# A change to a kernel

A Trainium2 kernel in raw Bass. Each change is traced through the code before it is run; then its result is given, and at the end why.

## The inputs

From the reference program:

~~~python
D_MODEL = 1024
BATCH = 1
SEQ = 512
DEPTH = 2
DEC_BATCH = 1
DEC_SEQ = 64
PAST_LEN = 512
CHUNK = 64
N_A_LAYERS = DEPTH // 2
N_B_LAYERS = DEPTH - N_A_LAYERS
M_HEADS = 8
M_DV = D_MODEL // M_HEADS
M_DK = M_DV // 2
M_IN = 2 * M_HEADS * M_DK + 2 * D_MODEL + 2 * M_HEADS
A_HEADS = 8
A_DH = D_MODEL // (2 * A_HEADS)
N_BUCKETS = 32
MAX_DISTANCE = 128
Q_BLOCK = 128
D_FF = -(-8 * D_MODEL // (3 * 256)) * 256
EPS = 1e-6
NEG_BIG = -1e30
kernel_name = 'yoco_mlstm_diffattn_stream_step'
_drawn_inputs = setup_inputs
def setup_inputs(seed: int = 0) -> dict:
    key = jax.random.key(seed)
    ks = jax.random.split(key, 40)
    def nrm(k, shape, scale):
        return jax.random.normal(k, shape, jnp.float32) * scale
    def gain(k, shape):
        return 1.0 + nrm(k, shape, 0.02)
    fan = D_MODEL ** -0.5
    b_in = nrm(ks[12], (N_A_LAYERS, M_HEADS), 0.1)
    b_f = jnp.linspace(3.0, 6.0, M_HEADS, dtype=jnp.float32)[None, :] + nrm(ks[13], (N_A_LAYERS, M_HEADS), 0.1)
    return {
        'x_prompt': nrm(ks[0], (BATCH, SEQ, D_MODEL), 1.0),
        'x_sample': nrm(ks[1], (DEC_BATCH, DEC_SEQ, D_MODEL), 1.0),
        'c_prompt': nrm(ks[2], (BATCH, D_MODEL), 1.0),
        'c_sample': nrm(ks[3], (DEC_BATCH, D_MODEL), 1.0),
        'state_mlstm_C': nrm(ks[4], (N_A_LAYERS, DEC_BATCH, M_HEADS, M_DK, M_DV), 0.1),
        'state_mlstm_n': nrm(ks[5], (N_A_LAYERS, DEC_BATCH, M_HEADS, M_DK), 0.1),
        'state_mlstm_m': jax.random.uniform(ks[6], (N_A_LAYERS, DEC_BATCH, M_HEADS), jnp.float32, 0.0, 2.0),
        'cache_k': nrm(ks[7], (DEC_BATCH, PAST_LEN, A_HEADS, 2, A_DH), 1.0),
        'cache_v': nrm(ks[8], (DEC_BATCH, PAST_LEN, A_HEADS, 2 * A_DH), 1.0),
        'ada_w': nrm(ks[9], (DEPTH, D_MODEL, 6 * D_MODEL), 0.5 * fan),
        'ada_b': nrm(ks[10], (DEPTH, 6 * D_MODEL), 0.02),
        'norm_g': gain(ks[11], (DEPTH, 2, D_MODEL)),
        'mlstm_w_in': nrm(ks[14], (N_A_LAYERS, D_MODEL, M_IN), fan),
        'mlstm_b_gates': jnp.concatenate([b_in, b_f], axis=-1),
        'mlstm_head_g': gain(ks[15], (N_A_LAYERS, M_HEADS, M_DV)),
        'mlstm_w_out': nrm(ks[16], (N_A_LAYERS, D_MODEL, D_MODEL), fan),
        'kv_norm_g': gain(ks[17], (D_MODEL,)),
        'w_k': nrm(ks[18], (D_MODEL, D_MODEL), fan),
        'w_v': nrm(ks[19], (D_MODEL, D_MODEL), fan),
        'k_norm_g': gain(ks[20], (A_DH,)),
        'attn_w_q': nrm(ks[21], (N_B_LAYERS, D_MODEL, D_MODEL), fan),
        'q_norm_g': gain(ks[22], (N_B_LAYERS, A_DH)),
        'attn_lambda': nrm(ks[23], (N_B_LAYERS, 4, A_DH), 0.1),
        'attn_head_g': gain(ks[24], (N_B_LAYERS, 2 * A_DH)),
        'attn_w_o': nrm(ks[25], (N_B_LAYERS, D_MODEL, D_MODEL), fan),
        'rel_bias': nrm(ks[26], (N_BUCKETS, A_HEADS), 0.5),
        'ffn_w_gate': nrm(ks[27], (DEPTH, D_MODEL, D_FF), fan),
        'ffn_w_up': nrm(ks[28], (DEPTH, D_MODEL, D_FF), fan),
        'ffn_w_down': nrm(ks[29], (DEPTH, D_FF, D_MODEL), D_FF ** -0.5),
    }
def setup_inputs(seed=0):
    import zlib
    import numpy as np
    out = dict(_drawn_inputs(seed))
    spreads = {}
    factors = {'mlstm_head_g': 8.0,
     'kv_norm_g': 2.85,
     'k_norm_g': 2.943,
     'q_norm_g': 8.0,
     'attn_head_g': 99.202,
     'cache_v': 35.438}
    for name, (base, spread) in spreads.items():
        noise = np.random.default_rng([zlib.crc32(name.encode()), seed]).standard_normal(out[name].shape)
        drawn = base * np.exp(spread * noise) if base else spread * noise
        out[name] = __import__('jax').numpy.asarray(drawn.astype(out[name].dtype))
    for name, factor in factors.items():
        out[name] = (out[name] * factor).astype(out[name].dtype)
    return out
~~~

## The kernel

This version passes the check below. Parts that the changes do not touch are left out, as marked.

~~~python
import math
from contextlib import ExitStack
import numpy as np
import concourse.bass as bass
from concourse import mybir
F32 = mybir.dt.float32
F32R = mybir.dt.float32r
ALU = mybir.AluOpType
ACT = mybir.ActivationFunctionType
AX = mybir.AxisListType
P = 128
D = 1024
KT = D // P
TP, TS = 512, 64
T = TP + TS
HT = T // 2
# ... lines 17 to 23 left out
FH = FT // 2
# ... lines 25 to 32 left out
FFN_HALF = 2 * FH + KT
U_AK = U_FFN0 + 2 * FFN_HALF
U_AQ0, U_AV, U_AQ, U_AO = U_AK + 8, U_AK + 10, U_AK + 16, U_AK + 24
U_FFN1 = U_AK + 32
def down_units():
    return [f + hf * FFN_HALF + 2 * FH for f in (U_FFN0, U_FFN1) for hf in range(2)]
# ... lines 39 to 52 left out
A_IN, A_HN, A_FFN0, A_KV, A_Q, A_O, A_FFN1 = range(7)
BUF = [0, 1, 0, 1, 0, 0, 1]
# ... lines 55 to 68 left out
    def wait(self, but=0):
# ... lines 70 to 82 left out
def build(nc, x_in, cond, consts, small, oh_line, table, w_stream, w_down, ada_w, c0n_in, kcache, vcache,
          line_dram, y_out, cp_out, cs_out, m_out, k_out, vp_out, vs_out):
    with ExitStack() as ctx:
        sem = lambda name: ctx.enter_context(nc.semaphore(name))
# ... lines 87 to 190 left out
        def head_part(part, h, c0=0, c1=T):
            return (early_hi, early_lo)[part][h][:, c0:c1] if h < 4 else act[BUF[A_O]][part][:, h, c0:c1]
# ... lines 193 to 205 left out
        evac = [sem(f"evac{s}") for s in range(2)]
# ... lines 207 to 210 left out
        lo_ready = [sem(f"lo_ready{a}") for a in range(7)]
        waited = sem("waited")
        dve_step, act_step, pool_step = sem("dve_step"), sem("act_step"), sem("pool_step")
# ... lines 214 to 239 left out
        y_stored = sem("y_stored")
        mix_sum, mix_hi_ready, mix_lo_ready = sem("mix_sum"), sem("mix_hi_ready"), sem("mix_lo_ready")
        sum_ready, ring_hi, ring_lo, ring_used, last_done, first_kept, block_sum, block_read = (
            sem(n) for n in ("sum_ready", "ring_hi", "ring_lo", "ring_used", "last_done", "first_kept", "block_sum", "block_read"))
# ... lines 244 to 248 left out
        def product_used(eng, hf, g):
# ... lines 250 to 252 left out
            else:
                eng.wait_ge(unit_done, U_FFN1 + hf * FFN_HALF + 2 * FH + 2 * n + 2)
        def ring_free(eng, hf, g):
            if g >= 4:
                product_used(eng, hf, g - 4)
            else:
                eng.wait_ge(unit_done, U_FFN1 + hf * FFN_HALF + 2 * FH - (g < 2))
# ... lines 260 to 288 left out
        def wait_evac(eng, u0, i=0):
            if u0 // 2 > 0:
                eng.wait_ge(evac[u0 % 2], i + u0 // 2)
        def separate(eng):
            eng.sem_inc(waited, 1)
        @block.sync
        def _(sp):
# ... lines 296 to 420 left out
            for h in range(1, H):
                load_unit(U_AQ + 2 + h) if h < H - 2 else load_out(h - (H - 2))
                load_head(h)
                if h == 1:
                    sp.wait_ge(evac[1], (U_AQ + 2) // 2)
# ... lines 426 to 432 left out
            for hf in range(2):
                f, d = U_FFN1 + hf * FFN_HALF, U_FFN1 + hf * FFN_HALF + 2 * FH
# ... lines 435 to 445 left out
        def _(pool):
# ... lines 447 to 478 left out
            for h in range(-1, H):
# ... lines 480 to 483 left out
                if h >= 1:
# ... lines 485 to 487 left out
                    if 2 <= h <= 5:
                        pool.wait_ge(lo_ready[A_O], (0, 0, 1, 1, 3, 4)[h])
# ... lines 490 to 503 left out
            def sum_blocks(hf, n):
                d = U_FFN1 + hf * FFN_HALF + 2 * FH + 2 * n
# ... lines 506 to 523 left out
            for hf in range(2):
                f = U_FFN1 + hf * FFN_HALF
# ... lines 526 to 534 left out
        def _(pe):
            mm = pe.matmul
            def project(u0, i, parts, nk=KT, shift=0, ready=None, bank=None, k0=0, k1=None, weights=None):
                s = u0 % 2
                weights = weights or w_parts[s]
                b = 2 * s if bank is None else bank
                if k0 == 0:
                    pe.wait_ge(lo_split, i * 2 + (u0 + 1))
                    wait_evac(pe, u0, i)
                for k in range(k0, nk if k1 is None else k1):
                    if ready:
                        pe.wait_ge(ready[0], ready[1] + k)
                    for n, (wp, ap) in enumerate(SPLIT3):
                        for half in range(2):
                            n_cols = HT + 2 * (half and shift)
                            last = mm(psum[:, b + half, 0:n_cols], weights[wp][:, k, :],
                                      parts[ap][:, k, half * HT:half * HT + n_cols],
                                      start=(k == 0 and n == 0), stop=(k == nk - 1 and n == 2))
                if k1 is None:
                    last.then_inc(unit_done, 1)
# ... lines 555 to 568 left out
            def project_values(u0, a, tails, ada0=None, between=None, free=None, banks=(range(TT), range(TT))):
                parts = act[BUF[a]]
# ... lines 571 to 609 left out
            def first_step(k):
                if k == 0:
                    pe.wait_ge(line_done, 2)
                for u in range(2):
                    project(u, 0, act[0], ready=(lo_ready[A_IN], 1), k0=k, k1=k + 1 if k < KT - 1 else None)
# ... lines 615 to 629 left out
            project(U_Q + 1, 0, act[0], weights=w_q1)
            modulate(0)
            for p in range(1, 4):
                project(U_Q + 2 * p, 0, act[0])
                project(U_Q + 2 * p + 1, 0, act[0])
# ... lines 635 to 647 left out
            def turn_keys(tt):
# ... lines 649 to 651 left out
                if tt == 0:
                    pe.wait_ge(wexp_ready, 1)
                    pe.wait_ge(evac[0], 5)
                    pe.wait_ge(evac[1], 4)
# ... lines 656 to 706 left out
            for h in range(H):
# ... lines 708 to 710 left out
                if h >= 1:
                    pe.wait_ge(evac[(U_O + h - 1) % 2], (U_O + h - 1) // 2 + 1)
                project(U_O + h, 0, act[0], bank=0, k1=6)
                if h >= 1:
                    core_turn(h - 1)
                project(U_O + h, 0, act[0], bank=0, k0=6)
# ... lines 717 to 719 left out
                    pe.wait_ge(mod_ready, 1)
                if h % 2 == 1:
                    modulate(8 + h // 2)
                core_values(h)
            project(U_OUT, 0, act[1], ready=(lo_ready[A_HN], 1), k1=5)
            core_turn(H - 1)
            project(U_OUT, 0, act[1], ready=(lo_ready[A_HN], 1), k0=5, k1=KT - 1)
            project(U_OUT + 1, 0, act[1], k1=2)
            project(U_OUT, 0, act[1], ready=(lo_ready[A_HN], 1), k0=KT - 1)
            project(U_OUT + 1, 0, act[1], k0=2)
            pe.wait_ge(mod_ready, 2)
            modulate(12)
            for p in range(1, 4):
                project(U_OUT + 2 * p, 0, act[1])
                project(U_OUT + 2 * p + 1, 0, act[1])
                modulate(12 + p)
            def mixed(j, ap, k):
                even, odd = 2 * k, 2 * k + 1
                return (hid[ap][:, even, 0:HT],
                        hid[ap][:, odd, 0:HT],
                        hid[0][:, even, HT:T] if ap else mix_hi[:, 2, k],
                        hid[1][:, even, HT:T] if ap else mix_hi[:, 3, k],
                        (mix_lo if ap else mix_hi)[:, 0, k],
                        (mix_lo if ap else mix_hi)[:, 1, k],
                        hid[ap][:, odd, HT:T])[j]
            def out_pair(hf, n):
                d, tiles = U_FFN1 + hf * FFN_HALF + 2 * FH + 2 * n, FH * (2 + hf)
                b0, b1, b2 = ((4, 5, 6), (7, 0, 1))[n % 2]
                read = 32 * hf + 8 * n
                def product(j, bank, stop=True):
                    g = 7 * n + j
                    pe.wait_ge(ring_lo, 28 * hf + g + 1)
                    for k in range(MK):
                        for i, (wp, ap) in enumerate(SPLIT3):
                            last = mm(psum[:, bank, 0:HT], w_ring[:, (g + 2) % 4, wp, k, :], mixed(j, ap, k),
                                      start=(k == 0 and i == 0), stop=(stop and k == MK - 1 and i == 2))
                    return last
                def last_tile(j, half, bank, start=False):
                    for i, (wp, ap) in enumerate(SPLIT3):
                        last = mm(psum[:, bank, 0:HT], w_last[j][:, wp, :], hid[ap][:, 2 * MK, half * HT:(half + 1) * HT],
                                  start=(start and i == 0), stop=(i == 2))
                    return last
                if n >= 2:
                    pe.wait_ge(block_read, read - 16 + 8)
                elif n == 1:
                    pe.wait_ge(evac[0], (d - 3) // 2 + 1)
                if n == 0:
                    pe.wait_ge(hid_ready, tiles + 2 * MK - 1)
                product(0, b0).then_inc(ring_used, 1)
                if n == 0:
                    pe.wait_ge(hid_ready, tiles + 2 * MK)
                product(1, b1, stop=False).then_inc(ring_used, 1)
                if n == 0:
                    pe.wait_ge(mix_lo_ready, 2 * MK * (hf + 1))
                product(2, b2, stop=False).then_inc(ring_used, 1)
                if n == 0:
                    pe.wait_ge(hid_ready, tiles + FH)
                pe.wait_ge(lo_split, d + 1)
                last_tile(0, 0, b1)
                pe.wait_ge(lo_split, d + 2)
                last_tile(1, 0, b2)
                if n >= 1:
                    pe.wait_ge(block_read, read - 8 + 3)
                last_tile(1, 1, 3, start=True).then_inc(last_done, 1)
                pe.wait_ge(first_kept, 4 * hf + n + 1)
                product(3, b0).then_inc(ring_used, 1)
                pe.wait_ge(block_read, read + 1)
                product(4, b1).then_inc(ring_used, 1)
                pe.wait_ge(block_read, read + 2)
                product(5, b2).then_inc(ring_used, 1)
                pe.wait_ge(block_read, read + 4)
                product(6, b0, stop=False)
                last_tile(0, 1, b0).then_inc(unit_done, 2)
# ... lines 793 to 804 stand in the diff
                    loop(pe, FH - 1, hidden_pair)
                    for n in range(KT // 2):
                        out_pair(hf, n)
            def ffn(u0, a, norm, hid0):
                for hf in range(2):
                    f = u0 + hf * FFN_HALF
                    project(f, 0, act[BUF[a]], shift=1, ready=(lo_ready[a], 2) if hf == 0 else None)
                    if hf == 0:
                        pe.wait_ge(vn_ready, H)
                        norm_sums(norm)
                    project(f + 1, 0, act[BUF[a]], shift=1)
                    if hf == 1:
                        modulate_four(6)
                    def hidden_four(i):
                        for j in range(4):
                            project(f + 2 + j, i * 2, act[BUF[a]], shift=1)
                        modulate_four(7 * hf, i)
                    loop(pe, (FH - 1) // 2, hidden_four)
                    d = f + 2 * FH
                    project(d, 0, hid, nk=FH, ready=(hid_ready, hid0 + FH * hf + 1))
                    project(d + 1, 0, hid, nk=FH)
                    if hf == 0:
                        modulate_four(5)
                    def down_pair(i):
                        project(d + 2, i, hid, nk=FH)
                        project(d + 3, i, hid, nk=FH)
                    loop(pe, KT // 2 - 1, down_pair)
            ffn(U_FFN0, A_FFN0, N_FFN0, 0)
            def head_sums(c0, i=0):
                pe.wait_ge(ksq_ready, i * 2 + (c0 + 1))
                if c0 > 0:
                    pe.wait_ge(ky_ready, i * 2 + c0)
                    pe.wait_ge(kz_ready, i * 2 + c0)
                else:
                    pe.wait_ge(rstd_ready, 3)
                for half in range(2):
                    last = mm(psum[:, 6 + half, 0:HT], cst[:, C_BLK:C_BLK + P], ksq[:, half * HT:(half + 1) * HT],
                              start=True, stop=True)
                last.then_inc(kms_ready, 1)
            def att_scores(g):
                h, qt = divmod(g, 5)
                if qt == 0:
                    pe.wait_ge(stream_in[h % 2], 80 * (h // 2 + 1))
                    pe.wait_ge(k_ready, H + h + 1)
                if g >= 2:
                    pe.wait_ge(scored, g - 1)
                elif g == 0:
                    wait_evac(pe, U_AV + 4)
                else:
                    pe.wait_ge(v_tail, 4)
                b = 2 * ((g + 1) % 2)
                if qt < 4:
                    nk = (qt + 1) * P
                    for c in range(2):
                        r = slice(DK * c, DK * c + DK)
                        last = mm(psum[:, b + c, 0:nk], q_sb[r, h % 2, qt * P:(qt + 1) * P], kt_sb[h][r, 0:nk], start=True, stop=True)
                else:
                    for c in range(2):
                        r = slice(DK * c, DK * c + DK)
                        q = q_sb[r, h % 2, TP:T]
                        mm(psum[r, b, 0:HT], q, kc_sb[h % 2][r, 0:HT], start=True, stop=True)
                        mm(psum[r, b + 1, 0:PAST - HT], q, kc_sb[h % 2][r, HT:PAST], start=True, stop=True)
                        last = mm(psum[r, b + 1, PAST - HT:HT], q, kt_sb[h][r, TP:T], start=True, stop=True)
                last.then_inc(sc_mm, 1)
            project(U_AK, 0, act[1], ready=(lo_ready[A_KV], 1))
            pe.wait_ge(ms_read, 2)
            pe.wait_ge(y0_ready, 2)
            pe.wait_ge(mod_ready, 4)
            norm_sums(N_KV)
            for tt in range(TT):
                t0 = min(tt * P, T - P)
                last = mm(psum[:, 4, tt:tt + 1], tmp[:, 1, t0:t0 + P], cst[:, C_MEAN:C_MEAN + 1], start=True, stop=True)
            last.then_inc(ms_ready, 1)
            project(U_AK + 1, 0, act[1])
            head_sums(0)
            def key_pair(i):
                project(U_AK + 2, i, act[1])
                head_sums(1, i)
                project(U_AK + 3, i, act[1])
                head_sums(2, i)
            loop(pe, 3, key_pair)
            project(U_AQ0, 0, act[0], shift=1, ready=(lo_ready[A_Q], 2))
            head_sums(H - 1)
            project(U_AQ0 + 1, 0, act[0], shift=1)
# ... lines 889 to 981 left out
            def out_part(f):
# ... lines 983 to 985 left out
                if f == 0:
                    pe.wait_ge(evac[(U_AQ + 7) % 2], (U_AQ + 7) // 2 + 1)
                    pe.wait_ge(lo_ready[A_O], 4)
# ... lines 989 to 1052 left out
            for k in range(4):
                pe.wait_ge(lo_ready[A_O], 5 + k)
# ... lines 1055 to 1067 left out
        def _(sa):
# ... lines 1069 to 1082 left out
            def shift_hi(a, c):
                af(act[BUF[a]][0][:, :, T:TW], mod[:, c * KT:(c + 1) * KT, :], ACT.Copy).then_inc(hi_ready[a], 1)
            def scaled_hi(a, scale, m0, i=0):
                m = i * 2 + m0
                for g, c0, c1 in grp:
                    last = af(act[BUF[a]][0][:, m, c0:c1], x[:, m, c0:c1], ACT.Copy, scale=scale(m, g))
# ... lines 1089 to 1094 left out
            for tile, k0, k1 in ((cs_tiles[0], 0, 4), (cs_tiles[1], 4, 7), (cs_tiles[2], 7, 8)):
                af(tile[:, :, 0:2], cs_in[:, k0:k1, :], ACT.Silu).then_inc(silu_ready, 1)
# ... lines 1097 to 1112 left out
            af(as2(row(R_F)), psum[32:32 + H, 0:2, 0:HT], ACT.Identity,
               bias=sml[32:32 + H, S_BG:S_BG + 1]).then_inc(evac[0], 1)
# ... lines 1115 to 1119 left out
            for m in range(8):
                u = U_Q + m
                sa.wait_ge(unit_done, u + 1)
                af(as2(qk[:, m, :]), halves(2 * (u % 2)), ACT.Copy, scale=1.0 if m < 4 else DK ** -0.5).then_inc(evac[u % 2], 1)
# ... lines 1124 to 1133 left out
            def mixer_values(nh):
                sa.wait_ge(unit_done, U_V + 4 * nh + 4)
                for tt in (0, 1, 4) if nh == 0 else (4, 0, 1):
# ... lines 1137 to 1139 left out
                    if tt == 1:
                        last.then_inc(evac[0], 2)
# ... lines 1142 to 1176 left out
            for h in range(H + 1):
# ... lines 1178 to 1188 left out
                if h < H:
                    u = U_O + h
                    sa.wait_ge(unit_done, u + 1)
                    af(as2(sg[:, h % 2, :]), halves(0), ACT.Sigmoid).then_inc(evac[u % 2], 1)
# ... lines 1193 to 1202 left out
            def feed(u0, norm, feeds, ready=None):
                def pair(i):
                    for j in range(2):
                        if ready:
                            sa.wait_ge(ready, i * 2 + (j + 1))
                        else:
                            sa.wait_ge(evac[(u0 + j) % 2], i + ((u0 + j) // 2 + 1))
# ... lines 1210 to 1215 left out
            def hidden(c0, u0):
                def tile(i, first=False):
                    sa.wait_ge(evac[1], i + (u0 // 2 + 1))
# ... lines 1219 to 1228 left out
            def ring_part(hf, g):
                n, j = divmod(g, 7)
                d, name = U_FFN1 + hf * FFN_HALF + 2 * FH + 2 * n, PRODUCTS[j]
# ... lines 1232 to 1238 left out
            def hidden_mixed(hf):
                c0, u0 = FH * (2 + hf), U_FFN1 + hf * FFN_HALF
                def tile(i, odd, between=()):
                    sa.wait_ge(evac[1], i + (u0 // 2 + 1))
# ... lines 1243 to 1261 left out
                for g in range(7 * (KT // 2)):
                    n, j = divmod(g, 7)
                    if j == 0:
# ... lines 1265 to 1267 left out
                        else:
                            sa.wait_ge(block_read, 32 * hf + 8 * n - 4)
# ... lines 1270 to 1274 left out
            feed(U_OUT, N_FFN0, [(A_FFN0, gain_of(1))])
            norm_guess(N_FFN0)
            hidden(0, U_FFN0)
            sa.wait_ge(unit_done, U_FFN0 + FFN_HALF)
            hidden(FH, U_FFN0 + FFN_HALF)
            sa.wait_ge(mod_ready, 4)
            shift_hi(A_Q, LAYER)
            feed(U_FFN0 + FFN_HALF + 2 * FH, N_KV, [(A_KV, kv_gain), (A_Q, gain_of(2))])
            def kq_square(c, u):
                s = u % 2
                kq = kf[:, c % 2, :]
                sa.wait_ge(evac[s], u // 2 + 1)
# ... lines 1287 to 1304 left out
            def att_values_out(nh):
                sa.wait_ge(unit_done, U_AV + 4 * nh + 4)
                for tt in (0, 1, 4):
# ... lines 1308 to 1310 left out
                    if tt == 1:
                        last.then_inc(evac[0], 2)
# ... lines 1313 to 1350 left out
                    sa.wait_ge(ov_ready, h)
                af(tmp[:, 5, TP:T], psum[:, 4, 448:512], ACT.Copy)
            def out_prompt(h):
                af(tmp[:, 5, 0:TP], psum[:, 5, :], ACT.Copy).then_inc(o_out, 1)
                sa.wait_ge(o_out, h + 1)
                if h >= 1:
                    sa.wait_ge(oms_ready, h)
                af(tmp[:, 0, :], tmp[:, 5, :], ACT.Square).then_inc(osq_ready, 1)
            def z_sample(h):
                sa.wait_ge(oms_ready, h + 1)
                if h >= 1:
                    sa.wait_ge(ov_ready, h)
                af(tmp[:, 1, TP:T], psum[:, 4, 448:512], ACT.Identity, bias=EPSC, scale=D / P)
            def z_prompt(h):
                af(tmp[:, 1, 0:TP], psum[:, 6, :], ACT.Identity, bias=EPSC, scale=D / P).then_inc(oz_ready, 1)
            def head_guess(h):
                sa.wait_ge(oz_ready, h + 1)
                steps(af(tmp[:, 2, :], tmp[:, 1, :], ACT.Ln))
                steps.wait()
                af(tmp[:, 2, :], tmp[:, 2, :], ACT.Exp, scale=-0.5).then_inc(oy_ready, 1)
            def head_hi(h):
                if h == 0:
                    sa.wait_ge(kv_stored, 192)
                elif h == 1:
                    sa.wait_ge(av_done, 20)
                elif h == 4:
                    sa.wait_ge(unit_done, U_AO)
                sa.wait_ge(ov_ready, h + 1)
                af(head_part(0, h), o_place[h][:, :], ACT.Copy, scale=ahg).then_inc(hi_ready[A_O], 1)
            sa.preload_act_table_set("natural_log_exp_and_others")
            hi_at = {(2, 2): 0, (4, 3): 1, (4, 4): 2, (5, 2): 3, (6, 2): 4, (7, 2): 5}
            for g in range(5 * H):
                p, s = divmod(g, 5)
                queries, out = 1 <= p < H - 1, p >= 1
                if g >= 2:
                    att_by_key(g - 2)
                late = p >= H - 2
                if s == 1 and queries and not late:
                    query_z(p + 1)
                elif s == 2 and out:
                    out_sample(p - 1)
                elif s == 3 and out and not late:
                    z_sample(p - 1)
                att_exp(g)
                if s == 1 and queries and late:
                    query_z(p + 1)
                elif s == 3 and late:
                    z_sample(p - 1)
                if s == 0 and p >= 1 and queries:
                    kq_square(H + p + 1, U_AQ + p + 1)
                elif s == 1 and queries:
                    query_guess(p + 1)
                elif s == 2 and out:
                    out_prompt(p - 1)
                elif s == 3 and out:
                    z_prompt(p - 1)
                elif s == 4 and out:
                    head_guess(p - 1)
                if (p, s) in hi_at:
                    head_hi(hi_at[p, s])
            att_by_key(5 * H - 2)
            att_by_key(5 * H - 1)
            out_sample(H - 1)
            out_prompt(H - 1)
            head_hi(H - 2)
            z_sample(H - 1)
            z_prompt(H - 1)
            head_guess(H - 1)
            head_hi(H - 1)
            shift_hi(A_FFN1, LAYER + SH_B)
            feed(U_AO, N_FFN1, [(A_FFN1, gain_of(3))], ready=o_x)
            norm_guess(N_FFN1)
            sa.wait_ge(kv_stored, 192)
# ... lines 1424 to 1436 stand in the diff
            grp = ((0, 0, TP), (1, TP, T))
            parts3 = ((0, 0, HT, 0), (1, 0, PH, 0), (1, PH, HT, 1))
            tt_, ts_, stt = ve.tensor_tensor, ve.tensor_scalar, ve.scalar_tensor_tensor
            def set_gain(n, c):
                return stt(out=gain[:, n], in0=mod[:, 8 * c:8 * c + 8, :], scalar=1.0,
                           in1=sml[:, S_NG + 16 * n:S_NG + 16 * n + 16].rearrange("p (m g) -> p m g", g=2),
                           op0=ALU.add, op1=ALU.mult)
            def modulation(n0, n1, done, norm=None):
                p, units = (n0 - ADA_START) // 2, n1 - n0
                cols = rstd[:, 0:32 * units]
                ve.wait_ge(ada_mv, p + units // 2)
                steps(ve.transpose(cols, pair_rows(p, units // 2)))
                steps.wait()
                last = tt_(mod[:, n0:n1, :], by_unit(cols)[:, :, 0:2],
                           sml[:, S_ADAB + 2 * n0:S_ADAB + 2 * n1].rearrange("p (m g) -> p m g", g=2), ALU.add)
                if norm:
                    steps(last)
                    steps.wait()
                    last = set_gain(*norm)
                last.then_inc(mod_ready, 1)
                ve.wait_ge(mod_ready, done)
            def modulation_four(q, i=0):
                ve.wait_ge(quad_mv, i + (q + 1))
                ve.transpose(quad_cols, quad_rows).then_inc(quad_free, 1)
                ve.wait_ge(quad_free, i + (q + 2))
                n0 = ADA_QUADS + 4 * q
                tt_(mod[:, bass.ds(i * 4 + n0, 4), :], by_unit(quad_cols)[:, :, 0:2],
                    sml[:, bass.ds(i * 8 + (S_ADAB + 2 * n0), 8)].rearrange("p (m g) -> p m g", g=2), ALU.add).then_inc(quad_mod, 1)
            def newton(y, z, t, out):
                steps(tt_(t, y, y, ALU.mult))
                steps.wait()
                steps(stt(out=t, in0=t, scalar=-0.5, in1=z, op0=ALU.mult, op1=ALU.mult))
                steps.wait()
                return stt(out=out, in0=t, scalar=1.5, in1=y, op0=ALU.add, op1=ALU.mult)
            def norm_rstd(n):
                ve.wait_ge(ms_ready, n + 1 + (n > N_KV))
                ts_(as2(tmp[:, 2, :]), halves(6), EPS, None, ALU.add).then_inc(ms_read, 1)
                ve.wait_ge(ms_read, n + 1 + (n > N_KV))
                ve.wait_ge(y0_ready, n + 1 + (n > N_KV))
                newton(rstd[:, :], tmp[:, 2, :], tmp[:, 3, :], rstd[:, :]).then_inc(rstd_ready, 1)
                ve.wait_ge(rstd_ready, n + 1)
            def acc_clear(sums=0):
                if sums:
                    ve.wait_ge(ms_ready, sums)
                steps(ve.memset(tmp[:, 1, :], 0.0))
                steps.wait()
            def acc_tile(n, m0, i=0):
                ve.wait_ge(sq_ready, i * 2 + (8 * n + m0 + 1))
                if 8 * n + m0 > 0:
                    ve.wait_ge(acc_done, i * 2 + (8 * n + m0))
                sq = tmp[:, (0, 3, 4)[m0 % 3] if n == N_IN else 0, :]
                tt_(tmp[:, 1, :], tmp[:, 1, :], sq, ALU.add).then_inc(acc_done, 1)
            def shift_lo(a, c):
                ve.wait_ge(hi_ready[a], 1)
                tt_(act[BUF[a]][1][:, :, T:TW], mod[:, 8 * c:8 * c + 8, :], act[BUF[a]][0][:, :, T:TW].bitcast(F32),
                    ALU.subtract).then_inc(lo_ready[a], 1)
            def scaled_lo(a, scale, m0, i=0):
                m = i * 2 + m0
                ve.wait_ge(hi_ready[a], i * 2 + (m0 + 1 + SHIFT[a]))
                for g, c0, c1 in grp:
                    last = stt(out=act[BUF[a]][1][:, m, c0:c1], in0=x[:, m, c0:c1], scalar=scale(m, g),
                               in1=act[BUF[a]][0][:, m, c0:c1].bitcast(F32), op0=ALU.mult, op1=ALU.subtract)
                last.then_inc(lo_ready[a], 1)
            gain_of = lambda n: (lambda m, g: gain[:, n, m, g:g + 1])
            kv_gains = sml[:, S_KVG:S_KVG + 16].rearrange("p (m g) -> p m g", g=2)
            kv_gain = lambda m, g: kv_gains[:, m, g:g + 1]
            def residual(u0, c, norm=None, feeds=()):
                def pair(i):
                    for j in range(2):
                        s, m = (u0 + j) % 2, i * 2 + j
                        ve.wait_ge(unit_done, i * 2 + (u0 + j + 1))
                        for half, a0, a1, g in parts3:
# ... lines 1509 to 1511 left out
                        last.then_inc(evac[s], 1)
                        if feeds:
                            ve.wait_ge(evac[s], i + ((u0 + j) // 2 + 1))
# ... lines 1515 to 1519 left out
            def hidden(c0, u0, q0=None):
                def tile(i, first=False):
# ... lines 1522 to 1525 left out
                    tt_(as2(tmp[:, 2, :]), halves(2), as2(rstd[:, :]), ALU.mult).then_inc(evac[1], 1)
# ... lines 1527 to 1530 left out
                    tt_(as2(tmp[:, 3, :]), halves(0), as2(rstd[:, :]), ALU.mult).then_inc(evac[0], 1)
                    ve.wait_ge(evac[0], i + ((u0 + 1) // 2 + 1))
# ... lines 1533 to 1572 left out
            def first_lo(m):
                ve.wait_ge(hi_ready[A_IN], m + 1)
                tt_(act[0][1][:, m, 0:T], xr[:, m, :], act[0][0][:, m, 0:T].bitcast(F32), ALU.subtract).then_inc(lo_ready[A_IN], 1)
# ... lines 1576 to 1589 left out
            ve.wait_ge(evac[0], 1)
# ... lines 1591 to 1610 left out
            def mixer_values(nh):
# ... lines 1612 to 1614 left out
                last.then_inc(evac[1], 2)
# ... lines 1616 to 1715 left out
            def core_gate(h):
                u = U_O + h
                ve.wait_ge(turned, h + 1)
                ve.wait_ge(evac[u % 2], u // 2 + 1)
# ... lines 1720 to 1723 left out
            def gated_lo(h):
                ve.wait_ge(vn_ready, h + 1)
                ve.wait_ge(hi_ready[A_HN], h + 1)
                tt_(act[1][1][:, h, 0:T], hv[:, :], act[1][0][:, h, 0:T].bitcast(F32), ALU.subtract).then_inc(lo_ready[A_HN], 1)
# ... lines 1728 to 1739 left out
            ve.wait_ge(lo_ready[A_HN], H)
# ... lines 1741 to 1745 left out
            ve.sem_inc(quad_free, 1)
# ... lines 1747 to 1751 left out
            hidden(FH, U_FFN0 + FFN_HALF, q0=7)
# ... lines 1753 to 1758 left out
            residual(U_FFN0 + FFN_HALF + 2 * FH, GATE_B, N_KV, [(A_KV, kv_gain), (A_Q, gain_of(2))])
            def kq_raw(c, u):
# ... lines 1761 to 1766 left out
                tt_(as2(kf[:, c % 2, :]), halves(2 * s), as2(rstd[:, :]), ALU.mult).then_inc(evac[s], 1)
# ... lines 1768 to 1824 left out
            for nh in range(2):
# ... lines 1826 to 1830 left out
                last.then_inc(evac[1], 2)
# ... lines 1832 to 1836 left out
            def query_second(n):
# ... lines 1838 to 1840 left out
                tt_(kf[:, n % 2, HT:T], psum[:, 7, 0:HT], rstd[:, HT:T], ALU.mult).then_inc(evac[u % 2], 1)
# ... lines 1842 to 1868 left out
            def head_lo(h):
                ve.wait_ge(hi_ready[A_O], h + 1)
                stt(out=head_part(1, h), in0=o_place[h][:, :], scalar=ahg, in1=head_part(0, h).bitcast(F32),
                    op0=ALU.mult, op1=ALU.subtract).then_inc(lo_ready[A_O], 1)
# ... lines 1873 to 1885 left out
            def out_residual():
                for m in range(KT + 1):
                    if m < KT:
# ... lines 1889 to 1898 left out
                        if m in (4, 5):
                            ve.wait_ge(o_x, m + 1)
                            ve.sem_inc(evac[m - 4], 4)
                    if m > 0:
                        ve.wait_ge(o_x, m)
                        scaled_lo(A_FFN1, gain_of(3), m - 1)
# ... lines 1905 to 1939 left out
            shift_lo(A_FFN1, LAYER + SH_B)
# ... lines 1941 to 1943 left out
            def ring_rest(hf, g):
                n, j = divmod(g, 7)
                d, w = U_FFN1 + hf * FFN_HALF + 2 * FH + 2 * n, w_ring[:, (g + 2) % 4]
                ve.wait_ge(ring_hi, 28 * hf + g + 1)
                tt_(w[:, 1], w_block(d, PRODUCTS[j]), w[:, 0].bitcast(F32), ALU.subtract).then_inc(ring_lo, 1)
            def hidden_mixed(hf):
                c0, u0 = FH * (2 + hf), U_FFN1 + hf * FFN_HALF
                even, odd = as2(tmp[:, 1, :]), as2(tmp[:, 5, :])
                def tile(i, is_odd, gate_parts=(), up_parts=(), sums=None):
# ... lines 1953 to 1955 left out
                    ve.tensor_copy(shift_sb[:, 0, :], psum[:, 3, HT:HT + 2])
                    tt_(as2(tmp[:, 2, :]), halves(2), as2(rstd[:, :]), ALU.mult).then_inc(evac[1], 1)
                    for g in gate_parts:
                        ring_rest(hf, g)
                    ve.wait_ge(unit_done, i * 2 + (u0 + 2))
                    ve.wait_ge(hid_ready, i + c0)
                    ve.tensor_copy(shift_sb[:, 1, :], psum[:, 1, HT:HT + 2])
                    tt_(as2(tmp[:, 3, :]), halves(0), as2(rstd[:, :]), ALU.mult).then_inc(evac[0], 1)
                    ve.wait_ge(evac[0], i + ((u0 + 1) // 2 + 1))
                    ve.wait_ge(sg_ready, i + (c0 + 1))
                    for g, a0, a1 in grp:
                        last = stt(out=h[:, a0:a1], in0=tmp[:, 3, a0:a1], scalar=shift_sb[:, 1, g:g + 1],
                                   in1=tmp[:, 4, a0:a1], op0=ALU.add, op1=ALU.mult)
                    last.then_inc(hf_ready, 1)
                    ve.wait_ge(hf_ready, i + (c0 + 1))
                    if sums:
                        sums()
                    for g in up_parts:
                        ring_rest(hf, g)
                    ve.wait_ge(hhi_ready, i + (c0 + 1))
                    tt_(hid[1][:, i, :], h, hid[0][:, i, :].bitcast(F32), ALU.subtract).then_inc(hid_ready, 1)
                def two_tiles(i, gate_parts=(), up_parts=()):
                    done = lambda n: i * 2 + (2 * MK * hf + n)
                    summed = lambda n: i * 3 + (3 * MK * hf + n)
                    def first_sums():
                        mix = as2(tmp[:, 0, :])
                        tt_(mix[:, 0], even[:, 1], even[:, 0], ALU.subtract)
                        tt_(mix[:, 1], odd[:, 1], even[:, 1], ALU.subtract).then_inc(mix_sum, 1)
                    tile(i * 2 + 1, True, sums=first_sums)
                    ve.wait_ge(mix_sum, summed(1))
                    tt_(even[:, 1], as2(tmp[:, 0, :])[:, 1], even[:, 0], ALU.add).then_inc(mix_sum, 1)
                    ve.wait_ge(mix_sum, summed(2))
                    tt_(even[:, 0], odd[:, 0], even[:, 1], ALU.subtract).then_inc(mix_sum, 1)
                    ve.wait_ge(mix_hi_ready, done(1))
                    tt_(mix_lo[:, 0:2, i, :], as2(tmp[:, 0, :]), mix_hi[:, 0:2, i, :].bitcast(F32), ALU.subtract).then_inc(mix_lo_ready, 1)
                    ve.wait_ge(mix_hi_ready, done(2))
                    tt_(hid_both[:, :, i * 2, HT:T], even, mix_hi[:, 2:4, i, :].bitcast(F32), ALU.subtract).then_inc(mix_lo_ready, 1)
                    ve.wait_ge(mix_lo_ready, done(2))
                    tile(i * 2 + 2, False, gate_parts, up_parts)
                tile(0, False)
                loop(ve, MK - 1, two_tiles)
                two_tiles(MK - 1, (0, 1), (2,))
                ring_rest(hf, 3)
            def residual_pairs(hf):
                d0 = U_FFN1 + hf * FFN_HALF + 2 * FH
                first, own, third = (tmp[:, r, c * HT:(c + 1) * HT] for r, c in ((0, 0), (0, 1), (1, 0)))
                def to_x(m, half, src, inc=None):
                    for h, a0, a1, g in parts3:
                        if h == half:
                            xs = x[:, m, half * HT + a0:half * HT + a1]
                            last = stt(out=xs, in0=src[:, a0:a1], scalar=mod[:, 8 * (LAYER + GATE_B) + m, g:g + 1], in1=xs,
                                       op0=ALU.mult, op1=ALU.add)
                            if inc is None or (half == 1 and g == 0):
                                steps(last)
                    if inc is not None:
                        last.then_inc(inc, 1)
                def add(dst, a, b):
                    tt_(dst, a, b, ALU.add).then_inc(block_sum, 1)
                    sums[0] += 1
                    ve.wait_ge(block_sum, sums[0])
                sums = [16 * hf]
                for g in range(7 * (KT // 2)):
                    n, j = divmod(g, 7)
                    m = 2 * n
                    b0, b1, b2 = (psum[:, b, 0:HT] for b in ((4, 5, 6), (7, 0, 1))[n % 2])
                    if j > 0:
                        product_used(ve, hf, g)
                    if j == 2:
                        ve.wait_ge(last_done, 4 * hf + n + 1)
                        ve.wait_ge(first_kept, 4 * hf + n + 1)
                        add(b1, b1, first)
                        to_x(m, 0, b1, block_read)
# ... lines 2028 to 2033 stand in the diff
                        tt_(own, b0, first, ALU.add).then_inc(block_read, 1)
                        ve.wait_ge(block_read, 32 * hf + 8 * n + 4)
                    elif j == 4:
                        add(third, b1, own)
                    elif j == 5:
                        tt_(own, b2, own, ALU.add).then_inc(block_read, 1)
                        ve.wait_ge(block_read, 32 * hf + 8 * n + 5)
                        add(b1, b1, own)
                        steps.wait()
                        to_x(m + 1, 1, b1, block_read)
                        ve.wait_ge(block_read, 32 * hf + 8 * n + 2)
                        to_x(m + 1, 0, own, block_read)
                    elif j == 6:
# ... lines 2047 to 2053 stand in the diff
            for hf in range(2):
                hidden_mixed(hf)
                residual_pairs(hf)
def _buckets():
    rel = np.arange(LINE) - 575
    nb, exact, far = 16, 8, 128
    n = np.abs(rel)
    large = exact + (np.log(np.maximum(n, 1).astype(np.float32) / np.float32(exact)) / np.float32(math.log(far / exact))
                     * np.float32(nb - exact)).astype(np.int32)
    return np.where(rel > 0, nb, 0) + np.where(n < exact, n, np.minimum(large, nb - 1))
def _constants():
    c = np.zeros((P, NCONST), np.float32)
    c[:, C_ID:C_ID + P] = np.eye(P)
    c[:, C_MEAN:C_MEAN + P] = 1.0 / D
    c[:, C_BLK:C_BLK + P] = np.kron(np.eye(2), np.ones((64, 64))) / 64
    c[:, C_HEAD:C_HEAD + P] = 1.0 / P
    c[:, C_OHC:C_OHC + 64] = np.eye(8).reshape(1, 64)
    c[:, C_CAUSAL:C_CAUSAL + P] = np.where(np.arange(P)[:, None] > np.arange(P)[None, :], NEG, 0.0)
    c[:, C_SEL2:C_SEL2 + 64] = np.tile(np.eye(64), (2, 1))
    c[:, C_ONE:] = 1.0
    line = (np.arange(32)[:, None] == _buckets()[None, :]).astype(np.float32)
    return c, line
def _by_tile(w):
    k, m = w.shape[0] // P, w.shape[1] // P
    return w.reshape(k, P, m, P).transpose(2, 1, 0, 3).reshape(m, P, k * P)
def _by_rows(w):
    return w.reshape(4, 2, P, 2, 512).transpose(3, 0, 2, 1, 4).reshape(8, P, 1024)
def _columns(v):
    return v.reshape(-1, P).T
def _small(i):
    s = np.zeros((P, NSMALL), np.float32)
    s[:, S_NG:S_NG + 64] = np.repeat(_columns(i["norm_g"].reshape(-1)), 2, axis=1)
    s[:, S_KVG:S_KVG + 16] = np.repeat(_columns(i["kv_norm_g"]), 2, axis=1)
    s[:, S_MHG:S_MHG + 8] = i["mlstm_head_g"][0].T
    s[:, S_KG] = np.tile(i["k_norm_g"], 2)
    s[:, S_QG] = np.tile(i["q_norm_g"][0], 2)
    s[:, S_AHG] = i["attn_head_g"][0]
    s[0:8, S_BG] = i["mlstm_b_gates"][0, 0:8]
    s[32:40, S_BG] = i["mlstm_b_gates"][0, 8:16]
    s[0:8, S_M0] = i["state_mlstm_m"][0, 0]
    s[:, S_LAM:S_LAM + 256] = i["attn_lambda"][0].reshape(1, 256)
    s[:, S_ADAB:] = np.repeat(_columns(i["ada_b"].reshape(-1)), 2, axis=1)
    return s
def _arrays(i):
    w_in = i["mlstm_w_in"][0]
    gates = np.zeros((D, P), np.float32)
    gates[:, 0:8] = w_in[:, 3072:3080]
    gates[:, 32:40] = w_in[:, 3080:3088]
    stream = [_by_tile(gates), _by_tile(w_in[:, 0:1024]), _by_rows(w_in[:, 1024:2048]), _by_tile(w_in[:, 2048:3072]),
              _by_tile(i["mlstm_w_out"][0])]
    down = []
    for l in range(2):
        gate, up = _by_tile(i["ffn_w_gate"][l]), _by_tile(i["ffn_w_up"][l])
        stream.append(np.stack([gate, up], axis=1).reshape(2 * FT, P, D))
        if l == 0:
            stream += [_by_tile(i["w_k"]), _by_rows(i["w_v"]), _by_tile(i["attn_w_q"][0]), _by_tile(i["attn_w_o"][0])]
        for hf in range(2):
            down.append(_by_tile(i["ffn_w_down"][l][hf * FH * P:(hf + 1) * FH * P]))
    consts, line = _constants()
    x = np.concatenate([i["x_prompt"][0], i["x_sample"][0]], axis=0)
    return {
        "x": x.T.reshape(KT, P, T).transpose(1, 0, 2),
        "cond": np.stack([_columns(i["c_prompt"][0]), _columns(i["c_sample"][0])], axis=2),
        "consts": consts,
        "small": _small(i),
        "oh_line": line,
        "table": i["rel_bias"],
        "w_stream": np.concatenate(stream),
        "w_down": np.concatenate(down),
        "ada_w": np.concatenate([_by_tile(i["ada_w"][l]) for l in range(2)]),
        "c0n": np.concatenate([i["state_mlstm_C"][0, 0], i["state_mlstm_n"][0, 0][:, :, None]], axis=2).transpose(1, 0, 2),
        "kcache": i["cache_k"][0].transpose(1, 2, 3, 0).reshape(H, P, PAST),
        "vcache": i["cache_v"][0].reshape(4, P, H, P).transpose(2, 1, 0, 3).reshape(H, P, 4 * P),
# ... lines 2127 to 2147 left out
~~~

## The check

Each version is built for the chip and then run in the instruction-level simulator with its race detector on. The run must end, and the outputs must be finite and agree with the reference within bounds. A version can fail by a data race, a semaphore race, a deadlock, NaN or inf, wrong values, a read of memory that it has not written, or a refusal by the build. The simulator fills memory that was never written with NaN and refuses most reads of bytes that still belong to an earlier tile.

## Change 1, to the kernel above

~~~diff
--- before.py
+++ after.py
@@ -793,12 +793,18 @@
             def ffn_last():
                 for hf in range(2):
                     f = U_FFN1 + hf * FFN_HALF
-                    project(f, 0, act[BUF[A_FFN1]], shift=1, ready=(lo_ready[A_FFN1], 2) if hf == 0 else None)
+                    feed, ready = act[BUF[A_FFN1]], (lo_ready[A_FFN1], 2)
                     if hf == 0:
+                        project(f, 0, feed, shift=1, ready=ready, k1=KT - 1)
+                        project(f + 1, 0, feed, shift=1, k1=4)
+                        project(f, 0, feed, shift=1, ready=ready, k0=KT - 1)
                         pe.wait_ge(oz_ready, H)
                         pe.wait_ge(oy_ready, H)
                         norm_sums(N_FFN1)
-                    project(f + 1, 0, act[BUF[A_FFN1]], shift=1)
+                        project(f + 1, 0, feed, shift=1, k0=4)
+                    else:
+                        project(f, 0, feed, shift=1)
+                        project(f + 1, 0, feed, shift=1)
                     def hidden_pair(i):
                         project(f + 2, i, act[BUF[A_FFN1]], shift=1)
                         project(f + 3, i, act[BUF[A_FFN1]], shift=1)
@@ -1424,13 +1430,15 @@
             hidden_mixed(0)
             sa.wait_ge(unit_done, U_FFN1 + FFN_HALF)
             hidden_mixed(1)
-            d = U_FFN1 + FFN_HALF + 2 * FH
-            for m in range(KT):
-                sa.wait_ge(evac[(d + m) % 2], (d + m) // 2 + 1)
-                sa.dma_start(y_out[:, m], x[:, m, :]).then_inc(y_stored, 16)
+            for n in range(KT // 2):
+                sa.wait_ge(block_read, 32 + 8 * n + 7)
+                sa.dma_start(y_out[:, 2 * n + 1], x[:, 2 * n + 1, :]).then_inc(y_stored, 16)
+                sa.dma_start(y_out[:, 2 * n, 0:HT], x[:, 2 * n, 0:HT]).then_inc(y_stored, 16)
+                sa.wait_ge(block_read, 32 + 8 * n + 8)
+                sa.dma_start(y_out[:, 2 * n, HT:T], x[:, 2 * n, HT:T]).then_inc(y_stored, 16)
             sa.wait_ge(m_stored, 16)
             sa.wait_ge(state_stored, 128)
-            sa.wait_ge(y_stored, 16 * KT)
+            sa.wait_ge(y_stored, 16 * (3 * KT // 2))
         @block.vector
         def _(ve):
             steps = Steps(ve, dve_step)
@@ -2028,6 +2036,8 @@
                         steps.wait()
                         to_x(m + 1, 0, b2, block_read)
                         to_x(m + 1, 1, psum[:, 3, 0:HT], block_read)
+                        ve.wait_ge(block_read, 32 * hf + 8 * n + 3)
+                        ve.sem_inc(evac[(d0 + m) % 2], 1)
                     elif j == 3:
                         if n > 0:
                             ve.wait_ge(evac[(d0 + m - 1) % 2], (d0 + m - 1) // 2 + 1)
@@ -2047,7 +2057,6 @@
                         add(b0, b0, third)
                         to_x(m, 1, b0, block_read)
                         ve.wait_ge(block_read, 32 * hf + 8 * n + 8)
-                        ve.sem_inc(evac[(d0 + m) % 2], 1)
                         ve.sem_inc(evac[(d0 + m + 1) % 2], 1)
                     if g + 4 < 7 * (KT // 2):
                         ring_rest(hf, g + 4)
~~~

### Trace

1. Hunks in order.
   - PE `ffn_last`, `hf == 0`: unit f runs k 0..6, then unit f+1 runs k 0..3, then f runs k 7, then `norm_sums`, then f+1 runs k 4..7. It touches `act[BUF[A_FFN1]]`, both `w_parts`, two bank pairs, `lo_split`, `evac`, `lo_ready`, `unit_done`. For `hf == 1` only the spelling changes.
   - ACT tail: 12 stores instead of 8, gated by `block_read` instead of `evac`; the final `y_stored` count changes.
   - DVE `residual_pairs`, j == 2: a new wait for `block_read` 32hf+8n+3 and the increment of `evac[(d0 + m) % 2]`.
   - DVE j == 6: that increment is removed.

2. Parity and banks. `hidden` pairs `evac[1]` with u0 and `evac[0]` with u0+1, so f is odd. With `b = 2 * s`, f fills banks 2 and 3, and f+1 fills banks 0 and 1. The columns are 288 and 290 fp32, inside one bank. The two open groups share no bank, so the `start` of f+1 cannot clear the written-bits of f; the Trainium skill's PSUM page gives the zero region as one bank × quadrants written. `norm_sums` goes between the parts, and `norm_rstd` reads its result from `halves(6)`, banks 6 and 7. Those are other banks again.

3. Operands of the split projections. Are all k tiles ready? `ready=(lo_ready[A_FFN1], 2)` gives waits 2..8 for k 0..6. The shift gives one increment and the eight tiles give eight, so 8 covers tiles 0..6. f+1 reads k 0..3 after that on the same engine. f at k = 7 waits for 9, which covers tile 7, and f+1 at k 4..7 follows. Every read is covered although f+1 passes no `ready`.

4. Flags and counts. `start` holds only at k == 0, `stop` only at k == 7. `k1 is None` holds only in the closing calls, so f increments `unit_done` first and f+1 second, the same order as before. Calls with k0 of 7 and 4 skip the `lo_split` and `wait_evac` lines, which the k0 = 0 calls have met.

5. Could waiting for the split of f+1 before f ends deadlock? f+1 uses `w_parts[0]`, last used by an even unit, not by f. The same shape already runs: `project(U_OUT + 1, 0, act[1], k1=2)` stands before the last k of U_OUT. The Pool lines for the split of these units are left out; no printed line makes the split of f+1 need f complete.

6. Banks 0 and 1 are now written before the `oz_ready` and `oy_ready` waits and before tile 7 is ready. Is an earlier reader still in them? f+1 waits for `evac[0] >= (f + 1) // 2`. The output projection's four increments come from `ve.wait_ge(o_x, m + 1)` then `ve.sem_inc(evac[m - 4], 4)`: m = 4 for `evac[0]`, m = 5 for `evac[1]`. So tiles 0..4 are read before bank 0 is granted, and tiles 0..5 before bank 2. In addition PE has passed `lo_ready` 8, which follows `o_x` 7, so tiles 0..6 are finished. Tile 7's reads come earlier on DVE than `scaled_lo` of tile 6, which makes that 8, so they are finished too. The lines giving its banks are left out; the grant at m = 4 for banks 0 and 1 and at m = 5 for banks 2 and 3 fits tiles 6 and 7 lying in the upper four. The moved waits `oz_ready` and `oy_ready` concern `psum[:, 4` and `psum[:, 6`, and still stand before `norm_sums`. No conflict is shown.

7. Names. `feed` and `ready` are locals of `ffn_last` in the PE block; the ACT function `feed` lives in another function. `hidden_pair` uses neither.

8. `block_read` counted for one n. At j == 2: `to_x(m, 0, b1, ...)` makes 1, `to_x(m + 1, 0, b2, ...)` 2, `to_x(m + 1, 1, psum[:, 3, ...])` 3. At j == 3: `own` makes 4. At j == 5: `own` makes 5, `to_x(m + 1, 1, b1, ...)` 6, `to_x(m + 1, 0, own, ...)` 7. At j == 6: `to_x(m, 1, b0, ...)` makes 8. That is 32 per hf, matching `32 * hf`. In half 1 the first part only steps and the second part increments, so each call counts once.

9. ACT stores with those numbers. For n = 0 the wait is 39: both halves of x[1] have their last write (6 and 7), and half 0 of x[0] its only write (1). At 40 half 1 of x[0] is written. For n = 1 the values are 47 and 48, for n = 3 they are 63 and 64. While the first two stores run, DVE writes x[2n, HT:T] only, which they do not read; later n write other tiles.

10. Is the stepped first part of half 1, columns HT..HT+PH, ordered with the store? Within one n, its own `dve_step` is not waited for after j == 5. The old store relied on the same DVE order: `evac` was raised after `block_read` 8 without a `steps.wait()`. Count 7 comes from a later DVE instruction than that part. The Trainium skill's TensorE page calls the VectorE queue strict FIFO, and its VectorE page cautions that the DRAIN between operations does not make a read-after-write safe; here the reader is gated by a later instruction's completion. The margin for tile m+1 shrinks by one count, while for tile m's half 1 the evidence is the immediately following part, as before.

11. Store total: 3 × 4 = 12 DMAs, 192. `16 * (3 * KT // 2)` = 16 × 12 = 192. The destinations are disjoint: x[2n+1] whole, x[2n] in 0:288 and 288:576.

12. The moved `evac`. d0 = f + 2·FH is odd, m is even, so the semaphore is `evac[1]`. Does any printed wait on it now pass too soon? The j == 3 wait uses d0+m-1, even, `evac[0]`; the out_pair wait for n == 1 names `evac[0]`. Those stay at j == 6. The one that passes earlier is `wait_evac(pe, f)` for hf = 1, needing the four odd down units of hf 0: it is met at n = 3, j == 2.

13. What does PE then write? Banks 2 and 3. out_pair uses 4, 5, 6, 7, 0, 1 and bank 3. Bank 3 is read at j == 2 by the call that makes count 3, and the new line waits for 32hf+8n+3 before the increment. out_pair itself reuses bank 3 on the same count, `read - 8 + 3`. Unit f+1 takes banks 0 and 1, which n = 3 uses as b1 and b2, and it still waits for `evac[0]`, raised after count 8. So DVE's late reads of 7, 0 and 1 meet PE only in 2 and 3.

14. Later waits. ACT's `sa.wait_ge(evac[1], i + (u0 // 2 + 1))` for hf 1 still needs the tile's own increment, since exactly u0//2 come before it. DVE alone raises `evac[1]` here, in queue order, so totals and order are unchanged. DVE's remaining `product_used` waits are satisfied by earlier PE work, and an early `unit_done` for f only raises the count. The new DVE wait for count 3 depends on already issued DVE work, so it cannot block for ever.

15. Weighing. No fault follows from the printed lines. The riskiest access is PE's early write of bank 3 for hf 1, closed by `ve.wait_ge(block_read, 32 * hf + 8 * n + 3)`; next is the early use of banks 0 and 1, closed by `wait_evac` with the m = 4 grant, partly in lines left out. The forecast is a pass.

Verdict before the run: it passes the check (chance of passing: 83 in 100).

### Result

The version passed the check.

## Why change 1 passed

A near version failed with a data race:

~~~text
RaceCondition: Single-core race (core 0)
READ(x_49) without proper synchronization with prior op WRITE(x_49) which is DVE instruction #1498, but this READ is only synchronized with DVE instructions through #1496. The current op is SDMA packets on HWDGE queue of Activation (qActDynamicHW) engines 0,1,2,3,4,5,6,7,8,9,10,11,12,13,14,15 (#14 on engine 0).
[cut]
~~~

From that version to this one:

~~~diff
--- before.py
+++ after.py
@@ -1431,11 +1431,13 @@
             sa.wait_ge(unit_done, U_FFN1 + FFN_HALF)
             hidden_mixed(1)
-            d = U_FFN1 + FFN_HALF + 2 * FH
-            for m in range(KT):
-                sa.wait_ge(evac[(d + m) % 2], (d + m) // 2 + 1)
-                sa.dma_start(y_out[:, m], x[:, m, :]).then_inc(y_stored, 16)
+            for n in range(KT // 2):
+                sa.wait_ge(block_read, 32 + 8 * n + 7)
+                sa.dma_start(y_out[:, 2 * n + 1], x[:, 2 * n + 1, :]).then_inc(y_stored, 16)
+                sa.dma_start(y_out[:, 2 * n, 0:HT], x[:, 2 * n, 0:HT]).then_inc(y_stored, 16)
+                sa.wait_ge(block_read, 32 + 8 * n + 8)
+                sa.dma_start(y_out[:, 2 * n, HT:T], x[:, 2 * n, HT:T]).then_inc(y_stored, 16)
             sa.wait_ge(m_stored, 16)
             sa.wait_ge(state_stored, 128)
-            sa.wait_ge(y_stored, 16 * KT)
+            sa.wait_ge(y_stored, 16 * (3 * KT // 2))
         @block.vector
         def _(ve):
~~~

The place where it could most easily have broken is the output store. DVE now runs `ve.sem_inc(evac[(d0 + m) % 2], 1)` at j == 2, after `block_read` 32hf+8n+3, but x[:, m, HT:T] for m = 2n gets its only write at j == 6, from `to_x(m, 1, b0, block_read)`, count 8.

The near version differs only in the ACT tail. It already raised `evac` early, yet still sent all of `x[:, m, :]` on `sa.wait_ge(evac[(d + m) % 2], (d + m) // 2 + 1)`. For even m that wait is met at j == 2. Its message names a read of x by DMA packets of qActDynamicHW against DVE write #1498, ordered only through #1496. Likely the write is the half-1 update of an even tile; the message names neither tile nor columns.

The passing version waits for 32+8n+7 before storing x[2n+1] and x[2n, 0:HT], and for 32+8n+8 before x[2n, HT:T]. The last writes have counts 6 and 7 for x[2n+1], and 1 and 8 for the halves of x[2n]. In the kernel before the change the late `sem_inc`, after count 8, protected the whole-tile store. The rule, from the code and the message: the awaited count must follow the last write of the bytes sent.

On a chip. No chip run of this version is shown, and a pass in the simulator leaves that open.

The trace in hindsight. Steps 8 and 9 decided it: they number the eight `block_read` increments and set each store against its tile's last write. Two clauses are wrong, without bearing on the result. In step 6 `oy_ready` does not concern PSUM: `head_guess` raises it after an Exp on `tmp[:, 2, :]`. In step 12 the out_pair wait for n == 1 is for unit d0 - 1, whose `evac[0]` increment comes from the hidden tile and not from j == 6. Recounted: 32 increments per half, waits 39 and 40 for n = 0, 63 and 64 for n = 3, and 12 × 16 = 192. Step 15 ranked bank 3 as the riskiest access, while the near version failed on the x stores, which step 9 had closed. Steps 5 and 6 rested partly on left-out lines, and step 6's placing of tiles 6 and 7 was a guess. For the simulator, the pass settles the doubts about the split of f+1, the early use of banks 0 and 1, and the stepped part in step 10.

To carry over. When a semaphore increment that releases a PSUM bank is moved earlier, list every other waiter on it, such as an output store, and check that each one's data has had its last write at the new point.
